# A change to a kernel

A Trainium2 kernel in Tile. Each change is traced through the code before it is run; then its result is given, and at the end why.

## The inputs

From the reference program:

~~~python
D_MODEL = 1024
BATCH = 1
SEQ = 256
DEPTH = 1
D_FF = 2816
EPS = 1e-6
N_HEADS_MLA = 16
QK_NOPE = 64
QK_ROPE = 32
QK_HEAD = QK_NOPE + QK_ROPE
V_HEAD = 64
Q_LORA = 384
KV_LORA = 256
ROPE_BASE = 10000.0
Q_BLOCK = 128
D_INNER = 2 * D_MODEL
SSM_HEAD_DIM = 64
SSM_HEADS = D_INNER // SSM_HEAD_DIM
SSM_GROUPS = 4
D_STATE = 128
CONV_WIDTH = 5
CHUNK = 128
XBC_DIM = D_INNER + 2 * SSM_GROUPS * D_STATE
IN_SPLITS = (Q_LORA, KV_LORA, QK_ROPE, D_INNER, XBC_DIM, SSM_HEADS, SSM_HEADS, D_MODEL, D_MODEL)
IN_DIM = sum(IN_SPLITS)
kernel_name = "hybrid_mla_bissd_macaron_block"
~~~

The reference program's inputs, by name, type and shape:

~~~text
x: float32 [1, 256, 1024]
positions: int32 [1, 256]
ffn1_norm: float32 [1, 1024]
ffn1_w_gate: float32 [1, 1024, 2816]
ffn1_w_up: float32 [1, 1024, 2816]
ffn1_w_down: float32 [1, 2816, 1024]
mix_norm: float32 [1, 1024]
w_in: float32 [1, 1024, 7904]
q_a_norm: float32 [1, 384]
w_q_b: float32 [1, 384, 1536]
kv_a_norm: float32 [1, 256]
w_kv_b: float32 [1, 256, 2048]
q_head_norm: float32 [1, 96]
k_head_norm: float32 [1, 96]
conv_w: float32 [1, 5, 1, 3072]
conv_b: float32 [1, 3072]
a_log_fwd: float32 [1, 32]
a_log_bwd: float32 [1, 32]
dt_bias_fwd: float32 [1, 32]
dt_bias_bwd: float32 [1, 32]
d_skip: float32 [1, 32]
ssm_norm: float32 [1, 2048]
w_attn_branch: float32 [1, 1024, 1024]
w_ssm_branch: float32 [1, 2048, 1024]
w_out: float32 [1, 1024, 1024]
ffn2_norm: float32 [1, 1024]
ffn2_w_gate: float32 [1, 1024, 2816]
ffn2_w_up: float32 [1, 1024, 2816]
ffn2_w_down: float32 [1, 2816, 1024]
~~~

## The kernel

This version passes the check below. Parts that the changes do not touch are left out, as marked.

~~~python
from contextlib import ExitStack
import numpy as np
import concourse.bass as bass
import concourse.tile as tile
from concourse import mybir
F32 = mybir.dt.float32
F32R = mybir.dt.float32r
I32 = mybir.dt.int32
AF = mybir.ActivationFunctionType
ALU = mybir.AluOpType
PSUM = bass.MemoryType.PSUM
P = 128
T = 256
DM = 1024
DFF = 2816
KD = DM // P
KF = DFF // P
EPS = 1e-6
RAWB, WB = 4, 4
NMM, NPL, NG = 3, 2, 3
EB, PRB, QKB = 4, 2, 2
PREF = (8, 10, 12, 14, 16, 18)
WPRI = 50
A0, DA = -0.0991, 0.1594
S0, DS, SF = 0.0193, 0.182, 0.896
F0, FS = 0.3821, 0.0646
NH = 16
HD = 96
NOPE = 64
ROPE = 32
HG = 2
NHG = NH // HG
G = 4
CW = 5
RHD = float(np.sqrt(HD))
PI = float(np.float32(np.pi))
V_F1, V_MIX, V_F2, V_QA, V_KVA, V_SSM, V_DSK, V_CW, V_CB = 0, 8, 16, 24, 27, 29, 45, 61, 181
V_N = 205
R_DTB, R_AL, R_GQ, R_GK, R_IF = 0, 64, 128, 224, 320
R_N = 336
C_ID, C_TF, C_TB, C_S1, C_S2 = 0, 128, 256, 384, 448
C_N = 480
def _parts(value, bits, n):
    out = []
    rest = value
    for _ in range(n - 1):
        e = np.floor(np.log2(abs(rest)))
        q = 2.0 ** (e - bits + 1)
        part = np.floor(rest / q) * q
        out.append(float(part))
        rest -= part
    out.append(float(np.float32(rest)))
    return out
def build(ctx, tc, A, out, dbg=None):
    nc = tc.nc
    V, S, TE = nc.vector, nc.scalar, nc.tensor
    dbg = dbg or {}
    def pool(name, bufs=1, **kw):
        return tc.tile_pool(name=name, bufs=bufs, **kw)
    cp = ctx.enter_context(pool("const"))
    rawp = ctx.enter_context(pool("raw", RAWB))
    wp = ctx.enter_context(pool("w", WB))
# ... lines 63 to 65 left out
    def dump(name, ap):
        if name in dbg:
            nc.sync.dma_start(dbg[name], ap)
    def copy(dst, src, scale=1.0):
        S.activation(dst, src, AF.Copy, scale=scale)
    def tt(dst, a, b, op):
        V.tensor_tensor(out=dst, in0=a, in1=b, op=op)
    def stt(dst, a, s, b, op0, op1):
        V.scalar_tensor_tensor(out=dst, in0=a, scalar=s, in1=b, op0=op0, op1=op1)
    def ts(dst, a, s1, s2, op0, op1=None):
        if op1 is None:
            V.tensor_scalar(out=dst, in0=a, scalar1=s1, scalar2=None, op0=op0)
        else:
            V.tensor_scalar(out=dst, in0=a, scalar1=s1, scalar2=s2, op0=op0, op1=op1)
    class Piece:
        def __init__(self, hi, lo):
            self.hi, self.lo = hi, lo
    def wload(src, sizes, pri=WPRI, pl=None, pool_lo=()):
        o = 0
        res = []
        for i, s in enumerate(sizes):
            raw = rawp.tile([P, 1088], F32, tag="raw", name="raw")
            nc.sync.dma_start(raw[:, :s], src[:, o:o + s])
            hi = (pl or wp).tile([P, 1024 if pl else 1088], F32R, tag="whi", name="whi")
            lo = (pl or wp).tile([P, 1024 if pl else 1088], F32R, tag="wlo", name="wlo")
            with tc.high_priority(pri):
                copy(hi[:, :s], raw[:, :s])
                if i in pool_lo:
                    nc.gpsimd.tensor_tensor(out=lo[:, :s], in0=raw[:, :s], in1=hi[:, :s], op=ALU.subtract)
                else:
                    tt(lo[:, :s], raw[:, :s], hi[:, :s], ALU.subtract)
            res.append(Piece(hi, lo))
            o += s
        return res
    def split(hi, lo, src, scale=None):
        if scale is None:
            copy(hi, src)
            tt(lo, src, hi, ALU.subtract)
        else:
            copy(hi, src, scale)
            stt(lo, src, scale, hi, ALU.mult, ALU.subtract)
    def wstat(ps, pieces, xs, k0, first, last):
        ks = [(pc, j) for pc, j0, n in pieces for j in range(j0, j0 + n)]
        for i, (pc, j) in enumerate(ks):
            w = slice(j * P, (j + 1) * P)
            xh, xl = xs[:, k0 + i, 0], xs[:, k0 + i, 1]
            TE.matmul(ps, pc.hi[:, w], xh, start=first and i == 0, stop=False)
            TE.matmul(ps, pc.hi[:, w], xl, start=False, stop=False)
            TE.matmul(ps, pc.lo[:, w], xh, start=False, stop=last and i == len(ks) - 1)
    def wstat2(ps, pieces, xs, k0, first, last):
        ks = [(pc, j) for pc, j0, n in pieces for j in range(j0, j0 + n)]
        for i, (pc, j) in enumerate(ks):
            w = slice(j * P, (j + 1) * P)
            a, b = first and i == 0, last and i == len(ks) - 1
            if not a:
                TE.matmul(ps[:, 0], pc.lo[:, w], xs[:, k0 + i, 0], start=False, stop=False)
            TE.matmul(ps, pc.hi[:, w], xs[:, k0 + i], start=a, stop=b)
            if a:
                TE.matmul(ps[:, 0], pc.lo[:, w], xs[:, k0 + i, 0], start=False, stop=False)
    def rsqrt(y, v, n):
        t = sm.tile([P, 8], I32, tag="rs_t", name="rs_t")[:, :n]
        a = sm.tile([P, 8], F32, tag="rs_a", name="rs_a")[:, :n]
        w = sm.tile([P, 8], F32, tag="rs_w", name="rs_w")[:, :n]
        ts(t, v.bitcast(I32), 1, None, ALU.logical_shift_right)
        ts(y.bitcast(I32), t, -1.0, float(0x5F3759DF), ALU.mult, ALU.add)
        ts(w, v, -0.5, None, ALU.mult)
        for _ in range(3):
            tt(a, y, y, ALU.mult)
            tt(a, a, w, ALU.mult)
            stt(y, a, 1.5, y, ALU.add, ALU.mult)
    vec = cp.tile([P, V_N], F32, name="vec")
    row = cp.tile([P, R_N], F32, name="row")
    cst = cp.tile([P, C_N], F32, name="cst")
    x = xp.tile([P, KD, T], F32, name="x")
    nc.scalar.dma_start(vec, A["vec"])
    nc.sync.dma_start(x[:, 0:2], A["xt"][:, 0:2])
    nc.scalar.dma_start(x[:, 2:4], A["xt"][:, 2:4])
    nc.scalar.dma_start(x[:, 4:8], A["xt"][:, 4:8])
    ident = cst[:, C_ID:C_ID + P]
    triF = cst[:, C_TF:C_TF + P]
    triB = cst[:, C_TB:C_TB + P]
    ones = cp.tile([P, P], F32, name="ones")
    V.memset(ones, 1.0)
    halfpi = cp.tile([P, 1], F32, name="halfpi")
    V.memset(halfpi, PI / 2)
    def token_sums(psp, sq, tag):
        ps = psp.tile([P, 512], F32, tag=tag, name="ps_sum")
        for t in range(2):
            TE.matmul(ps[:, t:t + 1], sq[:, t * P:(t + 1) * P], ones[:, 0:1], start=True, stop=True)
        return ps[:, 0:2]
    def token_rows(psp, r, tag):
        dg = sm.tile([P, 2, P], F32, tag="diag", name="diag", bufs=1)
        for t in range(2):
            ts(dg[:, t], ident, r[:, t:t + 1], None, ALU.mult)
        ps = psp.tile([P, 512], F32, tag=tag, name="ps_rows")
        TE.matmul(ps[:, :T], ones, dg.rearrange("p a b -> p (a b)"), start=True, stop=True)
        return ps[:, :T]
    def norm_rows(psp, sq, n, tag):
        v = sm.tile([P, 2], F32, tag="nv", name="nv")
        r = sm.tile([P, 2], F32, tag="nr", name="nr")
        ts(v, token_sums(psp, sq, tag), 1.0 / n, EPS, ALU.mult, ALU.add)
        rsqrt(r, v, 2)
        return token_rows(psp, r, tag)
    def xn_tiles():
        return xnp.tile([P, KD, 2, T], F32R, tag="xs", name="xs")
    class Norm:
        def __init__(self, vcol):
            self.xs = xn_tiles()
            self.vcol = vcol
            self.acc = sm.tile([P, T], F32, tag="nacc", name="nacc", bufs=1)
            self.n = 0
        def add(self, k):
            self.scale(k)
            self.square(k)
        def scale(self, k):
            g = vec[:, self.vcol + k:self.vcol + k + 1]
            split(self.xs[:, k, 0], self.xs[:, k, 1], x[:, k], g)
        def square(self, k):
            if self.n == 0:
                S.activation(self.acc, x[:, k], AF.Square)
            else:
                sq = sm.tile([P, T], F32, tag="nsq", name="nsq", bufs=1)
                S.activation(sq, x[:, k], AF.Square)
                tt(self.acc, self.acc, sq, ALU.add)
            self.n += 1
        def finish(self, psp, tag):
            R = sm.tile([P, T], F32, tag="R", name="R", bufs=1)
            copy(R, norm_rows(psp, self.acc, DM, tag))
            return R
    def ffn(norm, wgu, wd, after, hook=None):
        with ExitStack() as es:
            hp = es.enter_context(pool("h", reuse_waits="tile"))
            ev = es.enter_context(pool("ev", 3, reuse_waits="tile"))
            ps_mm = es.enter_context(pool("ps_f", 3, space=PSUM, reuse_waits="tile"))
            ps_r = es.enter_context(pool("ps_fr", 2, space=PSUM, reuse_waits="tile"))
            hs = hp.tile([P, KF, 2, T], F32R, name="hs")
            R = None
            for f in range(KF):
                ps = ps_mm.tile([P, 2, 2, T], F32, tag="mm", name="ps_gu")
# ... lines 205 to 217 left out
                if R is None:
                    R = norm.finish(ps_r, "r")
                gu = ev.tile([P, 2, T], F32, tag="gu", name="gu")
# ... lines 221 to 223 left out
                sg = ev.tile([P, T], F32, tag="sg", name="sg")
# ... lines 225 to 227 left out
            for d in range(KD):
                ps = ps_mm.tile([P, 2, 2, T], F32, tag="mm", name="ps_d")[:, 0]
                for c in range(2):
                    pcs = wload(wd[d, c], [768, 640])
                    wstat2(ps, [(pcs[0], 0, 6), (pcs[1], 0, 5)], hs, 11 * c, c == 0, c == 1)
                for i in range(2):
                    stt(x[:, d], ps[:, i], 0.5, x[:, d], ALU.mult, ALU.add)
                after(d)
    CCq = cp.tile([P, 2, ROPE], F32, name="CCq")
    SSq = cp.tile([P, 2, ROPE], F32, name="SSq")
    CCk = cp.tile([P, 2, ROPE], F32, name="CCk")
    SSk = cp.tile([P, 2, ROPE], F32, name="SSk")
    gqk = cp.tile([P, NOPE], F32, name="gqk")
    sel1 = cp.tile([P, 64], F32R, name="sel1")
    sel2 = cp.tile([P, 32], F32R, name="sel2")
    eye = cp.tile([P, P], F32R, name="eye")
    msk4 = cp.tile([P, 4, P], F32R, name="msk4")
    msk = (msk4[:, 2:4], msk4[:, 0:2], msk4[:, 1:3])
    aneg = cp.tile([P, 64], F32, name="aneg")
    def tables():
        H = ROPE // 2
        pos = sm.tile([P, 2], I32, tag="pos", name="pos", bufs=1)
        nc.sync.dma_start(pos, A["pos"])
        nc.sync.dma_start(row, A["row"])
        V.tensor_copy(sel1, cst[:, C_S1:C_S1 + 64])
        V.tensor_copy(sel2, cst[:, C_S2:C_S2 + 32])
        V.tensor_copy(eye, ident)
        ts(msk4[:, 0], ones, 1.0, 2.0 ** 100, ALU.subtract, ALU.mult)
        ts(msk4[:, 1], triB, 1.0, 2.0 ** 100, ALU.subtract, ALU.mult)
        ts(msk4[:, 2], triF, 1.0, 2.0 ** 100, ALU.subtract, ALU.mult)
        ts(msk4[:, 3], ones, 1.0, 2.0 ** 100, ALU.subtract, ALU.mult)
        posf = sm.tile([P, 2], F32, tag="posf", name="posf", bufs=1)
        V.tensor_copy(posf, pos)
        def tmp(name):
            return sm.tile([P, 2, H], F32, tag=name, name=name, bufs=1)
        r, n1, n2, s = tmp("rp_r"), tmp("rp_n1"), tmp("rp_n2"), tmp("rp_s")
        for t in range(2):
            ts(r[:, t], row[:, R_IF:R_IF + H], posf[:, t:t + 1], None, ALU.mult)
        MAGIC = 12582912.0
        big = _parts(2 * np.pi * 2.0 ** 14, 9, 6)
        one = _parts(2 * np.pi, 9, 4)
        ts(n1, r, 1.0 / (2 * np.pi * 2.0 ** 14), MAGIC, ALU.mult, ALU.add)
        ts(n1, n1, MAGIC, None, ALU.subtract)
        for c in big[:3]:
            stt(r, n1, -c, r, ALU.mult, ALU.add)
        ts(n2, r, 1.0 / (2 * np.pi), MAGIC, ALU.mult, ALU.add)
        ts(n2, n2, MAGIC, None, ALU.subtract)
        for c in one[:2]:
            stt(r, n2, -c, r, ALU.mult, ALU.add)
        for c in big[3:]:
            stt(r, n1, -c, r, ALU.mult, ALU.add)
        for c in one[2:]:
            stt(r, n2, -c, r, ALU.mult, ALU.add)
        ts(r, r, -3.1415925, 3.1415925, ALU.max, ALU.min)
        sin, cos = tmp("rp_sin"), tmp("rp_cos")
        S.activation(sin, r, AF.Sin)
        stt(s, r, -1.0, r, ALU.mult, ALU.max)
        S.activation(cos, s, AF.Sin, bias=halfpi, scale=-1.0)
        for CC, SS, g0, f in ((CCq, SSq, R_GQ + NOPE, 1.0), (CCk, SSk, R_GK + NOPE, RHD)):
            g1 = row[:, g0:g0 + H].unsqueeze(1).to_broadcast([P, 2, H])
            g2 = row[:, g0 + H:g0 + 2 * H].unsqueeze(1).to_broadcast([P, 2, H])
            stt(CC[:, :, 0:H], cos, f, g1, ALU.mult, ALU.mult)
            stt(CC[:, :, H:], cos, f, g2, ALU.mult, ALU.mult)
            stt(SS[:, :, 0:H], sin, -f, g2, ALU.mult, ALU.mult)
            stt(SS[:, :, H:], sin, f, g1, ALU.mult, ALU.mult)
        stt(gqk, row[:, R_GQ:R_GQ + NOPE], RHD, row[:, R_GK:R_GK + NOPE], ALU.mult, ALU.mult)
        dump("CCq", CCq)
        dump("SSq", SSq)
    n1 = Norm(V_F1)
    nm = Norm(V_MIX)
    pre_es = ctx.enter_context(ExitStack())
    first, pre = [], []
    def hook(f):
        if f == 0:
            nc.sync.dma_start(cst, A["cst"])
            for k in range(KD):
                n1.square(k)
        elif f == 3:
            tables()
        elif f in PREF:
            c, j = divmod(PREF.index(f), 2)
            if not first:
                pre.append(pre_es.enter_context(pool("pre", len(PREF), side="right")))
            first.extend(wload(A["w_in0"][c, :, 1024 * j:1024 * j + 1024], [1024], 0, pre[0]))
    ffn(n1, A["w_gu1"], A["w_d1"], lambda d: nm.add(d), hook)
    dump("x1", x)
    with ExitStack() as es:
        mp = es.enter_context(pool("mix", reuse_waits="tile"))
        m0_es = es.enter_context(ExitStack())
        m0 = m0_es.enter_context(pool("m0", reuse_waits="tile"))
        ps_mm = es.enter_context(pool("ps_mm", NMM, space=PSUM, reuse_waits="tile"))
        ps_pl = es.enter_context(pool("ps_pl", NPL, space=PSUM, reuse_waits="tile"))
        ps_g = es.enter_context(pool("ps_g", NG, space=PSUM, reuse_waits="tile"))
        def gbank(name):
            return ps_g.tile([P, 512], F32, tag="g", name=name)
        cqh = mp.tile([P, 3, T], F32R, name="cqh")
        cql = mp.tile([P, 3, T], F32R, name="cql")
        ckh = mp.tile([P, 2, T], F32R, name="ckh")
        ckl = mp.tile([P, 2, T], F32R, name="ckl")
        smt = m0.tile([P, 2, P], F32, name="smt")
        R = None
        craw = []
        for c in range(3):
            pcs, first = first[:2], first[2:]
            ps = ps_mm.tile([P, 2, T], F32, tag="mm", name="ps_in0")
            for j in range(2):
                wstat(ps[:, j], [(pcs[j], 0, KD)], nm.xs, 0, True, True)
            if R is None:
                R = nm.finish(ps_g, "g")
            cr = m0.tile([P, 2, T], F32, tag="cr", name="cr", bufs=3)
            tt(cr, ps, R.unsqueeze(1).to_broadcast([P, 2, T]), ALU.mult)
            craw += [cr[:, 0], cr[:, 1]]
        pre_es.close()
        ss = es.enter_context(pool("ssd", reuse_waits="tile", side="right"))
        xs = xn_tiles()
        for k in range(KD):
            xr = m0.tile([P, T], F32, tag="xr", name="xr", bufs=2)
            stt(xr, x[:, k], vec[:, V_MIX + k:V_MIX + k + 1], R, ALU.mult, ALU.mult)
            split(xs[:, k, 0], xs[:, k, 1], xr)
        def latent(src, hi, lo, vcol, n):
            acc = sm.tile([P, T], F32, tag="nacc", name="lacc", bufs=1)
            for i, s in enumerate(src):
                if i == 0:
                    S.activation(acc, s, AF.Square)
                else:
                    sq = sm.tile([P, T], F32, tag="nsq", name="lsq", bufs=1)
# ... lines 354 to 356 left out
            v = mp.tile([P, 2], F32, name=f"v_{vcol}", tag=f"v_{vcol}")
# ... lines 358 to 361 left out
        rk = mp.tile([P, 2], F32, name="rk")
        rsqrt(rk, vk, 2)
        hc = mp.tile([P, 2, 2], F32, name="hc")
# ... lines 365 to 370 left out
        H = ROPE // 2
        kr = mp.tile([P, 2, ROPE], F32, name="kr")
        krs = m0.tile([P, 2, ROPE], F32, name="krs")
        kss = mp.tile([P, 2], F32, name="kss")
        tt(krs, kpe, kpe, ALU.mult)
        V.tensor_reduce(out=kss, in_=krs, axis=mybir.AxisListType.X, op=ALU.add)
# ... lines 377 to 379 left out
        tt(kr, kr, krs, ALU.add)
        ts(hc[:, 1], kss, EPS * HD, None, ALU.add)
        u = m0.tile([P, 2, 64], F32, name="dt_u")
        e = m0.tile([P, 2, 64], F32, name="dt_e")
        dt = mp.tile([P, 2, 64], F32, name="dt")
        tt(u, smt[:, :, 0:64], row[:, R_DTB:R_DTB + 64].unsqueeze(1).to_broadcast([P, 2, 64]), ALU.add)
        stt(e, u, -1.0, u, ALU.mult, ALU.max)
        S.activation(e, e, AF.Exp, scale=-1.0)
        S.activation(aneg, row[:, R_AL:R_AL + 64], AF.Exp)
        q = m0.tile([P, 2, 64], F32, name="dt_q")
        ts(q, e, 2.0, None, ALU.add)
        V.reciprocal(out=q, in_=q)
        tt(e, e, q, ALU.mult)
        tt(q, e, e, ALU.mult)
        pl = m0.tile([P, 2, 64], F32, name="dt_p")
        ts(pl, q, 1.0 / 17.0, None, ALU.mult)
        for c in (15.0, 13.0, 11.0, 9.0, 7.0, 5.0, 3.0):
            stt(pl, pl, 1.0 / c, q, ALU.add, ALU.mult)
# ... lines 398 to 400 left out
        da = m0.tile([P, 2, 64], F32, name="da")
        stt(da, dt, -1.0, aneg.unsqueeze(1).to_broadcast([P, 2, 64]), ALU.mult, ALU.mult)
        dump("dt", dt)
        sgt = m0.tile([P, 2, P], F32, name="sgt")
        ts(sgt[:, 0], triF, 1.0, None, ALU.subtract)
        ts(sgt[:, 1], triB, 1.0, None, ALU.subtract)
        pa = gbank("ps_acs")
        for o, c, m in ((0, 0, sgt[:, 0]), (0, 1, triF), (32, 0, triB), (32, 1, sgt[:, 1])):
            TE.matmul(pa[:, c * 64 + o:c * 64 + o + 32], m, da[:, c, o:o + 32], start=True, stop=True)
        acs = mp.tile([P, 2, 64], F32, name="acs")
        V.tensor_copy(acs, pa[:, :P].rearrange("p (a b) -> p a b", a=2))
        nacs = mp.tile([P, 2, 64], F32, name="nacs")
        ts(nacs, acs, -1.0, None, ALU.mult)
        st1 = mp.tile([P, T], F32R, name="st1")
        st2 = mp.tile([P, T], F32R, name="st2")
        dup = m0.tile([P, 2, 2, P], F32, name="dup")
        for c in range(2):
            V.tensor_copy(dup[:, 0, c].rearrange("p (a b) -> p a b", a=2),
                          acs[:, c].unsqueeze(1).to_broadcast([P, 2, 64]))
            o = 32 * (1 - c)
            V.tensor_copy(dup[:, 1, c].rearrange("p (a b) -> p a b", a=4),
                          acs[:, c, o:o + 32].unsqueeze(1).to_broadcast([P, 4, 32]))
        pd = gbank("ps_dup")
        for i in range(2):
            for c in range(2):
                TE.transpose(pd[:, (2 * i + c) * P:(2 * i + c + 1) * P], dup[:, i, c], ident)
        copy(st1, pd[:, 0:T])
        tt(st1[64:128], pd[64:128, 0:T], st1[64:128], ALU.subtract)
        copy(st2, pd[:, T:2 * T])
        tt(st2[32:64], pd[32:64, T:2 * T], st2[32:64], ALU.subtract)
        dump("acs", acs)
        as_ = xn_tiles()
        ms = mp.tile([P, 8, 2, T], F32R, name="ms")
        mpb = mp.tile([P, 8, T], F32, name="mpb")
        m0_es.close()
        at_es = es.enter_context(ExitStack())
        at = at_es.enter_context(pool("attn", reuse_waits="tile"))
        def in_group(g):
            xz = []
            def pair(c):
                xc = ss.tile([P, 2, T], F32, tag="xz", name="xz", bufs=10)
                xz.append(xc)
                pcs = wload(A["w_in1"][g, c], [1024, 1024], pool_lo=(1,))
                ps = ps_mm.tile([P, 2, T], F32, tag="mm", name="ps_in1")
                for j in range(2):
                    wstat(ps[:, j], [(pcs[j], 0, KD)], xs, 0, True, True)
                for j in range(2 if c < 3 else 0):
                    i = 2 * c + j
                    ci = V_CW + (6 * g + i) * CW
                    cb = V_CB + 6 * g + i
                    S.activation(xc[:, j], ps[:, j], AF.Identity, bias=vec[:, cb:cb + 1],
                                 scale=vec[:, ci + 2:ci + 3])
                    for w in (0, 1, 3, 4):
                        s = w - 2
                        a0, a1 = max(0, -s), min(T, T - s)
                        stt(xc[:, j, a0:a1], ps[:, j, a0 + s:a1 + s], vec[:, ci + w:ci + w + 1],
                            xc[:, j, a0:a1], ALU.mult, ALU.add)
                if c >= 3:
                    last = S.activation(xc, ps, AF.Copy)
                if c == 4:
                    with tc.issue_after(last.ins), tc.high_priority():
                        for xc in xz:
                            S.activation(xc, xc, AF.Silu)
            return xz, [lambda c=c: pair(c) for c in range(5)]
        ends = [None, None]
        def attn_group(g):
            st = {}
            def proj():
                qs = at.tile([P, 2, HG * HD], F32, tag="qs", name="qs", bufs=1)
                kv = at.tile([P, 2, HG * P], F32, tag="kv", name="kv", bufs=2)
                (pw,) = wload(A["w_qkv"][g], [3 * HG * HD + 2 * HG * P])
                ko = 3 * HG * HD
                for t in range(2):
                    tk = slice(t * P, (t + 1) * P)
                    ps = gbank("ps_qkv")
                    pq, pk = ps[:, :HG * HD], ps[:, 256:256 + HG * P]
                    for k in range(3):
                        w = slice(k * HG * HD, (k + 1) * HG * HD)
                        TE.matmul(pq, cqh[:, k, tk], pw.hi[:, w], start=k == 0, stop=False)
                        TE.matmul(pq, cqh[:, k, tk], pw.lo[:, w], start=False, stop=False)
                        TE.matmul(pq, cql[:, k, tk], pw.hi[:, w], start=False, stop=k == 2)
                    for k in range(2):
                        w = slice(ko + k * HG * P, ko + (k + 1) * HG * P)
                        TE.matmul(pk, ckh[:, k, tk], pw.hi[:, w], start=k == 0, stop=False)
                        TE.matmul(pk, ckh[:, k, tk], pw.lo[:, w], start=False, stop=False)
                        TE.matmul(pk, ckl[:, k, tk], pw.hi[:, w], start=False, stop=k == 1)
                    copy(qs[:, t], pq)
                    copy(kv[:, t], pk, rk[:, t:t + 1])
                sq = at.tile([P, 512], F32, tag="pr", name="sq", bufs=PRB)[:, :2 * HG * HD].rearrange("p (t h d) -> p t h d", t=2, h=HG)
                v = at.tile([P, 2, 2, HG], F32, tag="hv", name="hv", bufs=2)
                r = at.tile([P, 2, 2, HG], F32, tag="hr", name="hr", bufs=2)
                q4 = qs.rearrange("p t (h d) -> p t h d", h=HG)
                k4 = kv[:, :, 0:HG * NOPE].rearrange("p t (h d) -> p t h d", h=HG)
                S.activation(sq, q4, AF.Square)
                V.tensor_reduce(out=v[:, 0], in_=sq, axis=mybir.AxisListType.X, op=ALU.add)
                S.activation(sq[:, :, :, :NOPE], k4, AF.Square)
                V.tensor_reduce(out=v[:, 1], in_=sq[:, :, :, :NOPE], axis=mybir.AxisListType.X, op=ALU.add)
                tt(v, v, hc.unsqueeze(3).to_broadcast([P, 2, 2, HG]), ALU.add)
                rsqrt(r.rearrange("p a b c -> p (a b c)"), v.rearrange("p a b c -> p (a b c)"), 4 * HG)
                qr = q4[:, :, :, NOPE:]
                m2 = at.tile([P, 2, HG, ROPE], F32, tag="m2", name="m2", bufs=1)
                b = [P, 2, HG, H]
                tt(m2[:, :, :, 0:H], qr[:, :, :, H:], SSq[:, :, 0:H].unsqueeze(2).to_broadcast(b), ALU.mult)
                tt(m2[:, :, :, H:], qr[:, :, :, 0:H], SSq[:, :, H:].unsqueeze(2).to_broadcast(b), ALU.mult)
                tt(qr, qr, CCq.unsqueeze(2).to_broadcast([P, 2, HG, ROPE]), ALU.mult)
                tt(qr, qr, m2, ALU.add)
                ka = at.tile([P, 2, HG, HD], F32, tag="ka", name="ka", bufs=1)
                kn = ka[:, :, :, :NOPE].rearrange("p t h d -> p (t h) d")
                tt(ka[:, :, :, :NOPE], k4, r[:, 1].unsqueeze(3).to_broadcast([P, 2, HG, NOPE]), ALU.mult)
                tt(kn, kn, gqk.unsqueeze(1).to_broadcast([P, 2 * HG, NOPE]), ALU.mult)
                tt(ka[:, :, :, NOPE:], kr.unsqueeze(2).to_broadcast([P, 2, HG, ROPE]),
                   r[:, 1].unsqueeze(3).to_broadcast([P, 2, HG, ROPE]), ALU.mult)
                rs = r[:, 0]
                st.update(qs=qs, kv=kv, ka=ka, rs=rs)
            def head(h):
# ... lines 516 to 520 left out
                qk = at.tile([P, 512], F32, tag="qk", name="qk", bufs=QKB)
# ... lines 522 to 526 left out
                mx = at.tile([P, 2], F32, tag="mx", name="mx", bufs=2)
# ... lines 528 to 530 left out
                pr = at.tile([P, 512], F32, tag="pr", name="pr", bufs=PRB).rearrange("p (a b) -> p a b", a=2)
                sm_ = at.tile([P, 2], F32, tag="sme", name="sme", bufs=2)
# ... lines 533 to 543 left out
                pT = at.tile([P, 2, T], F32, tag="pT", name="pT", bufs=2)
                copy(pT, pp.rearrange("p (a b) -> p a b", a=2))
                st[h] = pT
                if h % 2:
                    po = gbank("ps_o")
                    for kt in range(2):
                        for j in range(2):
                            hh_ = h - 1 + j
                            TE.matmul(po[64 * j:64 * j + 64, :T],
                                      kv[:, kt, HG * NOPE + hh_ * 64:HG * NOPE + (hh_ + 1) * 64],
                                      st[hh_][:, kt], start=kt == 0, stop=kt == 1)
                    i = g * HG // 2 + h // 2
                    split(as_[:, i, 0], as_[:, i, 1], po[:, :T])
            return [proj] + [lambda h=h: head(h) for h in range(HG)]
        def ssd_group(g, xz):
            st = {}
            def start():
                BT, CT = xz[0][:, 0], xz[0][:, 1]
                pc = gbank("ps_cb")
                for c in range(2):
                    TE.matmul(pc[:, c * T:(c + 1) * T], BT[:, c * P:(c + 1) * P], CT, start=True, stop=True)
                cb = ss.tile([P, 4, P], F32, tag="cb", name="cb", bufs=1)
                copy(cb, pc.rearrange("p (a b) -> p a b", a=4))
                cb = (cb[:, 0:2], cb[:, 2:4], cb[:, 0:4:3])
                st["cb"] = cb
                for c in range(2):
                    px = gbank("ps_xT")
                    for i in range(4):
                        TE.transpose(px[:, i * P:(i + 1) * P], xz[1 + i // 2][:, i % 2, c * P:(c + 1) * P], ident)
                    for d in range(2):
                        xd = ss.tile([P, 8, 64], F32, tag="xd", name="xd", bufs=4)
                        o = 32 * d + 8 * g
                        tt(xd, px.rearrange("p (h d) -> p h d", h=8),
                           dt[:, c, o:o + 8].unsqueeze(2).to_broadcast([P, 8, 64]), ALU.mult)
                        st[c, d] = xd
                st["y"] = ss.tile([P, 4, T], F32, tag="yg", name="yg", bufs=1)
            def pair(p):
                cb = st["cb"]
                M = []
                for i in range(3):
                    pp = ps_pl.tile([P, 2, T], F32, tag="pl", name="ps_pl")
                    E = ss.tile([P, 2, T], F32, tag="E", name="E", bufs=EB)
                    for j in range(2):
                        h = 8 * g + 2 * p + j
                        lh = sel1[:, 32 * i + h:32 * i + h + 1] if i < 2 else sel2[:, h:h + 1]
                        TE.matmul(pp[:, j], eye, msk[i], start=True, stop=False)
                        TE.matmul(pp[:, j], lh.to_broadcast([P, P]), st1 if i < 2 else st2, start=False, stop=True)
                    for j in range(2):
                        h = 8 * g + 2 * p + j
                        if i < 2:
                            o = 32 * i + h
                            ends[1] = S.activation(E[:, j], pp[:, j], AF.Exp, bias=nacs[:, i, o:o + 1])
                        else:
                            S.activation(E[:, j, 0:P], pp[:, j, 0:P], AF.Exp, bias=nacs[:, 0, 32 + h:33 + h])
                            ends[1] = S.activation(E[:, j, P:T], pp[:, j, P:T], AF.Exp, bias=nacs[:, 1, h:h + 1])
                    E4 = E.rearrange("p j (a b) -> p j a b", a=2)
                    tt(E4, E4, cb[i].unsqueeze(1).to_broadcast([P, 2, 2, P]), ALU.mult)
                    M.append(E)
                py = gbank("ps_y")
                plan = ((0, 0, 0, 0, T), (1, 1, 1, 0, T), (0, 1, 2, 0, P), (1, 0, 2, P, T))
                for n, (c, d, i, a, b) in enumerate(plan):
                    for j in range(2):
                        hh_ = 2 * p + j
                        TE.matmul(py[64 * j:64 * j + 64, a:b], st[c, d][:, hh_], M[i][:, j, a:b],
                                  start=n == 0, stop=n == 3)
                y = st["y"][:, p]
                dc = V_DSK + 4 * g + p
                stt(y, xz[1 + p // 2][:, p % 2], vec[:, dc:dc + 1], py[:, :T], ALU.mult, ALU.add)
                tt(y, y, xz[3 + p // 2][:, p % 2], ALU.mult)
            def finish():
                y = st["y"]
                sq = [ss.tile([P, 2, T], F32, tag="E", name="ysq", bufs=EB) for _ in range(2)]
                for i in range(2):
                    S.activation(sq[i], y[:, 2 * i:2 * i + 2], AF.Square)
                tt(sq[0], sq[0], sq[1], ALU.add)
                tt(sq[0][:, 0], sq[0][:, 0], sq[0][:, 1], ALU.add)
                pr = norm_rows(ps_g, sq[0][:, 0], 512.0, "g")
                for i in range(4):
                    sc = V_SSM + 4 * g + i
                    stt(y[:, i], y[:, i], vec[:, sc:sc + 1], pr, ALU.mult, ALU.mult)
                o = 4 * (g % 2)
                split(ms[:, o:o + 4, 0], ms[:, o:o + 4, 1], y)
                dump(f"m{g}", y)
            return [start] + [lambda p=p: pair(p) for p in range(4)] + [finish]
        def branch(b, c):
            pcs = wload(A["w_sb"][b, c], [1024, 1024], pool_lo=(1,))
            if b == 0:
                return halves(mpb[:, 2 * c:2 * c + 2], pcs, ms)
            ps = ps_mm.tile([P, 2, T], F32, tag="mm", name="ps_sb")
            for j in range(2):
                wstat(ps[:, j], [(pcs[j], 0, 8)], ms, 0, True, True)
            d = mpb[:, 2 * c:2 * c + 2]
            tt(d, d, ps, ALU.add)
        def halves(dst, pcs, xs):
            for j in range(2):
                ps = ps_mm.tile([P, 2, T], F32, tag="mm", name="ps_half")
                wstat2(ps, [(pcs[j], 0, 8)], xs, 0, True, True)
                copy(dst[:, j], ps[:, 1])
                tt(dst[:, j], ps[:, 0], dst[:, j], ALU.add)
        xz, units = in_group(0)
        for u_ in units:
            u_()
        gt = [None] * 8
        def gates(c):
            gt[c] = ss.tile([P, 2, T], F32, tag="xz", name="gt", bufs=10)
            pcs = wload(A["w_in2"][c], [1024, 1024], pool_lo=(1,))
            halves(gt[c], pcs, xs)
        plan = []
        def put(key, unit):
            plan.append((key, len(plan), unit))
        heads = [u_ for g in range(NHG) for u_ in attn_group(g)]
        for i, u_ in enumerate(heads):
            put(A0 + DA * i, u_)
        for g in range(G):
            for i, u_ in enumerate(ssd_group(g, xz)):
                put(g + (S0 + DS * i if i < 5 else SF), u_)
            if g + 1 < G:
                xz, fill = in_group(g + 1)
                if g == 2:
                    fill = fill + [lambda c=c: branch(0, c) for c in range(4)]
            else:
                fill = [lambda c=c: gates(c) for c in range(8)]
            for i, u_ in enumerate(fill):
                put(g + F0 + FS * i / len(fill), u_)
        for _, _, u_ in sorted(plan, key=lambda z: z[:2]):
            u_()
        with tc.issue_after(ends[0].ins), tc.issue_after(ends[1].ins):
            for c in range(8):
                S.activation(gt[c], gt[c], AF.Sigmoid)
        for c in range(4):
            pcs = wload(A["w_ab"][c], [1024, 1024])
            ps = ps_mm.tile([P, 2, T], F32, tag="mm", name="ps_ab")
# ... lines 676 to 688 left out
        for c in range(4):
            pcs = wload(A["w_o"][c], [1024, 1024])
            ps = ps_mm.tile([P, 2, T], F32, tag="mm", name="ps_o2")
# ... lines 692 to 698 left out
def _tiles(w):
    k, m = w.shape
    return w.reshape(k // P, P, m // P, P).transpose(2, 1, 0, 3)
def _pairs(t):
    n, p, k, m = t.shape
    return np.ascontiguousarray(t.reshape(n // 2, 2, p, k, m).transpose(0, 2, 1, 3, 4)).reshape(n // 2, p, 2 * k * m)
def _cols(v):
    return np.asarray(v).reshape(-1, P).T
# ... lines 707 to 720 left out
def prepare(inputs):
    I = {k: np.asarray(v) for k, v in inputs.items()}
    w = {k: v[0] for k, v in I.items() if k not in ("x", "positions")}
    B = {}
# ... lines 725 to 749 left out
    B["w_in2"] = _pairs(_tiles(win[:, ogt:ogt + 2 * DM]))
# ... lines 751 to 755 left out
    B["w_sb"] = np.stack([_pairs(_tiles(sb[:1024])), _pairs(_tiles(sb[1024:]))])
# ... lines 757 to 768 left out
def kernel(**inputs):
    import concourse.bacc as bacc
    from concourse.bass_utils import run_bass_kernel_spmd
    B = prepare(inputs)
    nc = bacc.Bacc("TRN2", target_bir_lowering=False, num_devices=1)
    A = {k: nc.dram_tensor(f"in_{k}", a.shape, mybir.dt.from_np(a.dtype), kind="ExternalInput").ap()
         for k, a in B.items()}
    o = nc.dram_tensor("out_0", (P, KD, T), F32, kind="ExternalOutput").ap()
# ... lines 777 to 783 left out
~~~

## The check

Each version is built for the chip and then run in the instruction-level simulator with its race detector on. The run must end, and the outputs must be finite and agree with the reference within bounds. A version can fail by a data race, a semaphore race, a deadlock, NaN or inf, wrong values, a read of memory that it has not written, or a refusal by the build. The simulator fills memory that was never written with NaN and refuses most reads of bytes that still belong to an earlier tile. Tile gives a tile its slot at its first write; tiles of one tag take their slots in the order in which the code first writes them, while other ready work may be reordered; a deadlock over slots is found when the kernel is built.

## Change 1, to the kernel above

~~~diff
--- before.py
+++ after.py
@@ -17,13 +17,21 @@
 KF = DFF // P
 EPS = 1e-6
 RAWB, WB = 4, 4
-NMM, NPL, NG = 3, 2, 3
-EB, PRB, QKB = 4, 2, 2
+NMM = 4
+NG = 8 - NMM
+EB, PRB, QKB = 6, 2, 2
 PREF = (8, 10, 12, 14, 16, 18)
-WPRI = 50
-A0, DA = -0.0991, 0.1594
-S0, DS, SF = 0.0193, 0.182, 0.896
-F0, FS = 0.3821, 0.0646
+WPRI = 30
+A0 = -0.0991
+DA = 0.1594
+S0 = 0.0868
+DS = 0.182
+SF = 0.896
+PLO = (1,)
+LA = 0.182
+LC = 0.05
+F0 = 0.2457
+FS = 0.7
 NH = 16
 HD = 96
 NOPE = 64
@@ -84,10 +92,10 @@
         o = 0
         res = []
         for i, s in enumerate(sizes):
-            raw = rawp.tile([P, 1088], F32, tag="raw", name="raw")
+            raw = rawp.tile([P, 1024], F32, tag="raw", name="raw")
             nc.sync.dma_start(raw[:, :s], src[:, o:o + s])
-            hi = (pl or wp).tile([P, 1024 if pl else 1088], F32R, tag="whi", name="whi")
-            lo = (pl or wp).tile([P, 1024 if pl else 1088], F32R, tag="wlo", name="wlo")
+            hi = (pl or wp).tile([P, 1024], F32R, tag="whi", name="whi")
+            lo = (pl or wp).tile([P, 1024], F32R, tag="wlo", name="wlo")
             with tc.high_priority(pri):
                 copy(hi[:, :s], raw[:, :s])
                 if i in pool_lo:
@@ -135,7 +143,7 @@
             stt(y, a, 1.5, y, ALU.add, ALU.mult)
     vec = cp.tile([P, V_N], F32, name="vec")
     row = cp.tile([P, R_N], F32, name="row")
-    cst = cp.tile([P, C_N], F32, name="cst")
+    cst = cp.tile([P, C_S1], F32, name="cst")
     x = xp.tile([P, KD, T], F32, name="x")
     nc.scalar.dma_start(vec, A["vec"])
     nc.sync.dma_start(x[:, 0:2], A["xt"][:, 0:2])
@@ -238,24 +246,13 @@
     CCk = cp.tile([P, 2, ROPE], F32, name="CCk")
     SSk = cp.tile([P, 2, ROPE], F32, name="SSk")
     gqk = cp.tile([P, NOPE], F32, name="gqk")
-    sel1 = cp.tile([P, 64], F32R, name="sel1")
-    sel2 = cp.tile([P, 32], F32R, name="sel2")
-    eye = cp.tile([P, P], F32R, name="eye")
-    msk4 = cp.tile([P, 4, P], F32R, name="msk4")
-    msk = (msk4[:, 2:4], msk4[:, 0:2], msk4[:, 1:3])
+    scr = tc.dram_tile([32, 6, P], F32, name="scr")
     aneg = cp.tile([P, 64], F32, name="aneg")
     def tables():
         H = ROPE // 2
         pos = sm.tile([P, 2], I32, tag="pos", name="pos", bufs=1)
         nc.sync.dma_start(pos, A["pos"])
         nc.sync.dma_start(row, A["row"])
-        V.tensor_copy(sel1, cst[:, C_S1:C_S1 + 64])
-        V.tensor_copy(sel2, cst[:, C_S2:C_S2 + 32])
-        V.tensor_copy(eye, ident)
-        ts(msk4[:, 0], ones, 1.0, 2.0 ** 100, ALU.subtract, ALU.mult)
-        ts(msk4[:, 1], triB, 1.0, 2.0 ** 100, ALU.subtract, ALU.mult)
-        ts(msk4[:, 2], triF, 1.0, 2.0 ** 100, ALU.subtract, ALU.mult)
-        ts(msk4[:, 3], ones, 1.0, 2.0 ** 100, ALU.subtract, ALU.mult)
         posf = sm.tile([P, 2], F32, tag="posf", name="posf", bufs=1)
         V.tensor_copy(posf, pos)
         def tmp(name):
@@ -299,7 +296,7 @@
     first, pre = [], []
     def hook(f):
         if f == 0:
-            nc.sync.dma_start(cst, A["cst"])
+            nc.sync.dma_start(cst, A["cst"][:, :C_S1])
             for k in range(KD):
                 n1.square(k)
         elif f == 3:
@@ -316,7 +313,6 @@
         m0_es = es.enter_context(ExitStack())
         m0 = m0_es.enter_context(pool("m0", reuse_waits="tile"))
         ps_mm = es.enter_context(pool("ps_mm", NMM, space=PSUM, reuse_waits="tile"))
-        ps_pl = es.enter_context(pool("ps_pl", NPL, space=PSUM, reuse_waits="tile"))
         ps_g = es.enter_context(pool("ps_g", NG, space=PSUM, reuse_waits="tile"))
         def gbank(name):
             return ps_g.tile([P, 512], F32, tag="g", name=name)
@@ -381,7 +377,7 @@
         ts(hc[:, 1], kss, EPS * HD, None, ALU.add)
         u = m0.tile([P, 2, 64], F32, name="dt_u")
         e = m0.tile([P, 2, 64], F32, name="dt_e")
-        dt = mp.tile([P, 2, 64], F32, name="dt")
+        dt = m0.tile([P, 2, 64], F32, name="dt")
         tt(u, smt[:, :, 0:64], row[:, R_DTB:R_DTB + 64].unsqueeze(1).to_broadcast([P, 2, 64]), ALU.add)
         stt(e, u, -1.0, u, ALU.mult, ALU.max)
         S.activation(e, e, AF.Exp, scale=-1.0)
@@ -409,25 +405,25 @@
             TE.matmul(pa[:, c * 64 + o:c * 64 + o + 32], m, da[:, c, o:o + 32], start=True, stop=True)
         acs = mp.tile([P, 2, 64], F32, name="acs")
         V.tensor_copy(acs, pa[:, :P].rearrange("p (a b) -> p a b", a=2))
-        nacs = mp.tile([P, 2, 64], F32, name="nacs")
-        ts(nacs, acs, -1.0, None, ALU.mult)
-        st1 = mp.tile([P, T], F32R, name="st1")
-        st2 = mp.tile([P, T], F32R, name="st2")
-        dup = m0.tile([P, 2, 2, P], F32, name="dup")
+        dup = m0.tile([P, 2, 2, 64], F32, name="dup")
+        V.tensor_copy(dup, acs.unsqueeze(2).to_broadcast([P, 2, 2, 64]))
+        pd = gbank("ps_dup")
         for c in range(2):
-            V.tensor_copy(dup[:, 0, c].rearrange("p (a b) -> p a b", a=2),
-                          acs[:, c].unsqueeze(1).to_broadcast([P, 2, 64]))
-            o = 32 * (1 - c)
-            V.tensor_copy(dup[:, 1, c].rearrange("p (a b) -> p a b", a=4),
-                          acs[:, c, o:o + 32].unsqueeze(1).to_broadcast([P, 4, 32]))
-        pd = gbank("ps_dup")
-        for i in range(2):
-            for c in range(2):
-                TE.transpose(pd[:, (2 * i + c) * P:(2 * i + c + 1) * P], dup[:, i, c], ident)
-        copy(st1, pd[:, 0:T])
-        tt(st1[64:128], pd[64:128, 0:T], st1[64:128], ALU.subtract)
-        copy(st2, pd[:, T:2 * T])
-        tt(st2[32:64], pd[32:64, T:2 * T], st2[32:64], ALU.subtract)
+            TE.transpose(pd[:, c * P:(c + 1) * P], dup[:, c].rearrange("p a b -> p (a b)"), ident)
+        acsT = m0.tile([P, T], F32, name="acsT")
+        copy(acsT[0:64], pd[0:64, 0:T])
+        for d in range(2):
+            a = acsT[32 * d:32 * d + 32].rearrange("p (a b) -> p a b", a=2)
+            o = 4 - 4 * d
+            nc.scalar.dma_start(scr[:, o:o + 2], a)
+            nc.scalar.dma_start(scr[:, 2 + d], a[:, 1 - d])
+        nl = mp.tile([P, 2, 64], F32, name="nl")
+        ts(u, dt, 2.0 ** -120, None, ALU.max)
+        S.activation(nl, u, AF.Ln)
+        S.activation(e, nl, AF.Exp, scale=-1.0)
+        tt(e, e, u, ALU.mult)
+        stt(nl, e, -1.0, nl, ALU.add, ALU.add)
+        tt(nl, nl, acs, ALU.subtract)
         dump("acs", acs)
         as_ = xn_tiles()
         ms = mp.tile([P, 8, 2, T], F32R, name="ms")
@@ -435,12 +431,13 @@
         m0_es.close()
         at_es = es.enter_context(ExitStack())
         at = at_es.enter_context(pool("attn", reuse_waits="tile"))
+        silu = {}
         def in_group(g):
             xz = []
             def pair(c):
                 xc = ss.tile([P, 2, T], F32, tag="xz", name="xz", bufs=10)
                 xz.append(xc)
-                pcs = wload(A["w_in1"][g, c], [1024, 1024], pool_lo=(1,))
+                pcs = wload(A["w_in1"][g, c], [1024, 1024], pool_lo=PLO)
                 ps = ps_mm.tile([P, 2, T], F32, tag="mm", name="ps_in1")
                 for j in range(2):
                     wstat(ps[:, j], [(pcs[j], 0, KD)], xs, 0, True, True)
@@ -460,7 +457,7 @@
                 if c == 4:
                     with tc.issue_after(last.ins), tc.high_priority():
                         for xc in xz:
-                            S.activation(xc, xc, AF.Silu)
+                            silu[g] = S.activation(xc, xc, AF.Silu)
             return xz, [lambda c=c: pair(c) for c in range(5)]
         ends = [None, None]
         def attn_group(g):
@@ -468,8 +465,7 @@
             def proj():
                 qs = at.tile([P, 2, HG * HD], F32, tag="qs", name="qs", bufs=1)
                 kv = at.tile([P, 2, HG * P], F32, tag="kv", name="kv", bufs=2)
-                (pw,) = wload(A["w_qkv"][g], [3 * HG * HD + 2 * HG * P])
-                ko = 3 * HG * HD
+                pw, pv = wload(A["w_qkv"][g], [3 * HG * HD, 2 * HG * P])
                 for t in range(2):
                     tk = slice(t * P, (t + 1) * P)
                     ps = gbank("ps_qkv")
@@ -480,10 +476,10 @@
                         TE.matmul(pq, cqh[:, k, tk], pw.lo[:, w], start=False, stop=False)
                         TE.matmul(pq, cql[:, k, tk], pw.hi[:, w], start=False, stop=k == 2)
                     for k in range(2):
-                        w = slice(ko + k * HG * P, ko + (k + 1) * HG * P)
-                        TE.matmul(pk, ckh[:, k, tk], pw.hi[:, w], start=k == 0, stop=False)
-                        TE.matmul(pk, ckh[:, k, tk], pw.lo[:, w], start=False, stop=False)
-                        TE.matmul(pk, ckl[:, k, tk], pw.hi[:, w], start=False, stop=k == 1)
+                        w = slice(k * HG * P, (k + 1) * HG * P)
+                        TE.matmul(pk, ckh[:, k, tk], pv.hi[:, w], start=k == 0, stop=False)
+                        TE.matmul(pk, ckh[:, k, tk], pv.lo[:, w], start=False, stop=False)
+                        TE.matmul(pk, ckl[:, k, tk], pv.hi[:, w], start=False, stop=k == 1)
                     copy(qs[:, t], pq)
                     copy(kv[:, t], pk, rk[:, t:t + 1])
                 sq = at.tile([P, 512], F32, tag="pr", name="sq", bufs=PRB)[:, :2 * HG * HD].rearrange("p (t h d) -> p t h d", t=2, h=HG)
@@ -562,71 +558,71 @@
                 pc = gbank("ps_cb")
                 for c in range(2):
                     TE.matmul(pc[:, c * T:(c + 1) * T], BT[:, c * P:(c + 1) * P], CT, start=True, stop=True)
-                cb = ss.tile([P, 4, P], F32, tag="cb", name="cb", bufs=1)
-                copy(cb, pc.rearrange("p (a b) -> p a b", a=4))
-                cb = (cb[:, 0:2], cb[:, 2:4], cb[:, 0:4:3])
+                cb = ss.tile([P, 6, P], F32, tag="cb", name="cb", bufs=1)
+                pc4 = pc.rearrange("p (a b) -> p a b", a=4)
+                copy(cb[:, 0:6:5], pc4[:, 2:0:-1])
+                for i, j, m in ((1, 3, triB), (2, 3, triF), (3, 0, triB), (4, 0, triF)):
+                    tt(cb[:, i], pc4[:, j], m, ALU.mult)
                 st["cb"] = cb
                 for c in range(2):
                     px = gbank("ps_xT")
                     for i in range(4):
                         TE.transpose(px[:, i * P:(i + 1) * P], xz[1 + i // 2][:, i % 2, c * P:(c + 1) * P], ident)
-                    for d in range(2):
-                        xd = ss.tile([P, 8, 64], F32, tag="xd", name="xd", bufs=4)
-                        o = 32 * d + 8 * g
-                        tt(xd, px.rearrange("p (h d) -> p h d", h=8),
-                           dt[:, c, o:o + 8].unsqueeze(2).to_broadcast([P, 8, 64]), ALU.mult)
-                        st[c, d] = xd
+                    st[c] = ss.tile([P, 8, 64], F32, tag="xt", name="xt", bufs=4)
+                    copy(st[c], px.rearrange("p (h d) -> p h d", h=8))
                 st["y"] = ss.tile([P, 4, T], F32, tag="yg", name="yg", bufs=1)
+            def decays(p):
+                for h in range(8 * g + 2 * p, 8 * g + 2 * p + 2):
+                    E = ss.tile([P, 6, P], F32, tag="E", name="E", bufs=EB)
+                    nc.gpsimd.dma_start(E, scr[h].unsqueeze(0).to_broadcast([P, 6, P]))
+                    for i, (c, w) in enumerate(((1, 32 + h), (1, h), (0, 32 + h), (0, h))):
+                        nc.gpsimd.tensor_scalar(out=E[:, 1 + i], in0=E[:, 1 + i], scalar1=acs[:, c, w:w + 1],
+                                                scalar2=None, op0=ALU.min)
+                    st["E", h] = E
+            def weights(p):
+                cb = st["cb"]
+                for h in range(8 * g + 2 * p, 8 * g + 2 * p + 2):
+                    E = st["E", h]
+                    with tc.issue_after(silu[g].ins):
+                        for a, n, c, w in ((0, 2, 1, 32 + h), (2, 1, 1, h), (3, 1, 0, 32 + h), (4, 2, 0, h)):
+                            ends[1] = S.activation(E[:, a:a + n], E[:, a:a + n], AF.Exp, bias=nl[:, c, w:w + 1])
+                    tt(E, E, cb, ALU.mult)
+                    tt(E[:, 1:5:3], E[:, 1:5:3], E[:, 2:4], ALU.add)
             def pair(p):
-                cb = st["cb"]
-                M = []
-                for i in range(3):
-                    pp = ps_pl.tile([P, 2, T], F32, tag="pl", name="ps_pl")
-                    E = ss.tile([P, 2, T], F32, tag="E", name="E", bufs=EB)
+                M = [st["E", 8 * g + 2 * p + j].rearrange("p a b -> p (a b)") for j in range(2)]
+                py = gbank("ps_y")
+                for c in range(2):
                     for j in range(2):
-                        h = 8 * g + 2 * p + j
-                        lh = sel1[:, 32 * i + h:32 * i + h + 1] if i < 2 else sel2[:, h:h + 1]
-                        TE.matmul(pp[:, j], eye, msk[i], start=True, stop=False)
-                        TE.matmul(pp[:, j], lh.to_broadcast([P, P]), st1 if i < 2 else st2, start=False, stop=True)
-                    for j in range(2):
-                        h = 8 * g + 2 * p + j
-                        if i < 2:
-                            o = 32 * i + h
-                            ends[1] = S.activation(E[:, j], pp[:, j], AF.Exp, bias=nacs[:, i, o:o + 1])
-                        else:
-                            S.activation(E[:, j, 0:P], pp[:, j, 0:P], AF.Exp, bias=nacs[:, 0, 32 + h:33 + h])
-                            ends[1] = S.activation(E[:, j, P:T], pp[:, j, P:T], AF.Exp, bias=nacs[:, 1, h:h + 1])
-                    E4 = E.rearrange("p j (a b) -> p j a b", a=2)
-                    tt(E4, E4, cb[i].unsqueeze(1).to_broadcast([P, 2, 2, P]), ALU.mult)
-                    M.append(E)
-                py = gbank("ps_y")
-                plan = ((0, 0, 0, 0, T), (1, 1, 1, 0, T), (0, 1, 2, 0, P), (1, 0, 2, P, T))
-                for n, (c, d, i, a, b) in enumerate(plan):
-                    for j in range(2):
-                        hh_ = 2 * p + j
-                        TE.matmul(py[64 * j:64 * j + 64, a:b], st[c, d][:, hh_], M[i][:, j, a:b],
-                                  start=n == 0, stop=n == 3)
+                        TE.matmul(py[64 * j:64 * j + 64, :T], st[c][:, 2 * p + j], M[j][:, 2 * T * (1 - c):2 * T * (1 - c) + T],
+                                  start=c == 0, stop=c == 1)
                 y = st["y"][:, p]
                 dc = V_DSK + 4 * g + p
                 stt(y, xz[1 + p // 2][:, p % 2], vec[:, dc:dc + 1], py[:, :T], ALU.mult, ALU.add)
                 tt(y, y, xz[3 + p // 2][:, p % 2], ALU.mult)
             def finish():
                 y = st["y"]
-                sq = [ss.tile([P, 2, T], F32, tag="E", name="ysq", bufs=EB) for _ in range(2)]
+                sq = [ss.tile([P, 6, P], F32, tag="E", name="ysq", bufs=EB)[:, 0:4].rearrange("p a b -> p (a b)") for _ in range(2)]
                 for i in range(2):
-                    S.activation(sq[i], y[:, 2 * i:2 * i + 2], AF.Square)
+                    S.activation(sq[i], y[:, 2 * i:2 * i + 2].rearrange("p a b -> p (a b)"), AF.Square)
                 tt(sq[0], sq[0], sq[1], ALU.add)
-                tt(sq[0][:, 0], sq[0][:, 0], sq[0][:, 1], ALU.add)
-                pr = norm_rows(ps_g, sq[0][:, 0], 512.0, "g")
+                tt(sq[0][:, 0:T], sq[0][:, 0:T], sq[0][:, T:], ALU.add)
+                pr = norm_rows(ps_g, sq[0][:, 0:T], 512.0, "g")
                 for i in range(4):
                     sc = V_SSM + 4 * g + i
                     stt(y[:, i], y[:, i], vec[:, sc:sc + 1], pr, ALU.mult, ALU.mult)
                 o = 4 * (g % 2)
                 split(ms[:, o:o + 4, 0], ms[:, o:o + 4, 1], y)
                 dump(f"m{g}", y)
-            return [start] + [lambda p=p: pair(p) for p in range(4)] + [finish]
+            def at(i):
+                return g + S0 + DS * i
+            put(at(0), start)
+            for p in range(4):
+                put(at(1 + p) - LA, lambda p=p: decays(p))
+                put(at(1 + p), lambda p=p: weights(p))
+                put(at(1 + p) + LC, lambda p=p: pair(p))
+            put(g + SF, finish)
         def branch(b, c):
-            pcs = wload(A["w_sb"][b, c], [1024, 1024], pool_lo=(1,))
+            pcs = wload(A["w_sb"][b, c], [1024, 1024], pool_lo=PLO)
             if b == 0:
                 return halves(mpb[:, 2 * c:2 * c + 2], pcs, ms)
             ps = ps_mm.tile([P, 2, T], F32, tag="mm", name="ps_sb")
@@ -646,7 +642,7 @@
         gt = [None] * 8
         def gates(c):
             gt[c] = ss.tile([P, 2, T], F32, tag="xz", name="gt", bufs=10)
-            pcs = wload(A["w_in2"][c], [1024, 1024], pool_lo=(1,))
+            pcs = wload(A["w_in2"][c], [1024, 1024], pool_lo=PLO)
             halves(gt[c], pcs, xs)
         plan = []
         def put(key, unit):
@@ -655,8 +651,7 @@
         for i, u_ in enumerate(heads):
             put(A0 + DA * i, u_)
         for g in range(G):
-            for i, u_ in enumerate(ssd_group(g, xz)):
-                put(g + (S0 + DS * i if i < 5 else SF), u_)
+            ssd_group(g, xz)
             if g + 1 < G:
                 xz, fill = in_group(g + 1)
                 if g == 2:
~~~

### Trace

1. The diff, hunk by hunk.
- Constants: NMM=4, NG=4, EB=6, new S0, LA, LC, F0, and FS=0.7 (was 0.0646).
- `wload`: raw, whi, wlo narrowed to 1024 columns.
- `cst` cut to 384 columns; sel1, sel2, eye, msk4 removed; DRAM tile `scr` [32,6,128] added.
- `ps_pl` removed; `dt` moves to `m0`.
- `acsT` stored to `scr` by four DMAs; `nl` is new.
- `silu[g]` recorded; `w_qkv` loaded as pieces of 576 and 512.
- `ssd_group`: `cb` gets six blocks, tag "xt" replaces "xd", units `decays`, `weights`, `pair` on tag "E".
- Plan keys come from `put` inside `ssd_group`.

2. Space. PSUM: `ps_mm` tiles [P,2,T] f32 are 2 KiB, so 4+4=8 banks. SBUF: E grows from 8 KiB to 18 KiB, cb by 1 KiB. Savings: the three weight tags 3 KiB, msk4/eye/sel about 2.9 KiB, cst 0.4 KiB, st1/st2 2 KiB, dt 0.5 KiB. Net growth is about 2 KiB. Pools at lines 63 to 65 are left out, so the total cannot be formed.

3. `wload` sizes. 576, 512, 768, 640 and 1024 fit 1024. `pv` begins at column 576, the old `ko`. The sizes in the left-out ffn lines are not printed. `dt` is read only by `da` and `ts(u, dt, ...)`, both before `m0_es.close()`.

4. `scr` contents. `acsT` row r, block c holds `acs[:, c, r]`; r<32 is forward. d=0: scr[4:6]=(F c0, F c1), scr[2]=F c1. d=1: scr[0:2]=(B c0, B c1), scr[3]=B c0. All six blocks are written. The min pairs block 1 with (1,32+h), 2 with (1,h), 3 with (0,32+h), 4 with (0,h): each matches its contents. Unclamped block 0 is B c0 minus B c1, block 5 is F c1 minus F c0; the zero point sits at the chunk boundary (`sgt`), so both exponents are at most 0. No overflow arises.

5. `cb`. pc4 block index is 2*(s chunk)+(t chunk). cb0=pc4[2] (s1,t0), cb5=pc4[1] (s0,t1), blocks 1,2 from pc4[3], blocks 3,4 from pc4[0]. `E[:, 1:5:3] += E[:, 2:4]` adds 2 into 1 and 3 into 4. `pair` c=0 reads columns 512:768 (blocks 4,5), c=1 reads 0:256 (blocks 0,1). The arithmetic agrees. GpSimd touches SBUF only. The j=0 and j=1 groups of `py` lie in different quadrants.

6. Plan keys relative to g. start 0.0868; decays 0.0868, 0.2688, 0.4508, 0.6328; weights 0.2688, 0.4508, 0.6328, 0.8148; pair 0.3188, 0.5008, 0.6828, 0.8648; finish 0.896. Five fills: 0.2457+0.14i = 0.2457, 0.3857, 0.5257, 0.6657, 0.8057. For g=2, nine fills at step 0.0778: in_group at 0.2457 to 0.5568, `branch(0,c)` at 0.6346 to 0.868. For g=3, gates at step 0.0875: 0.2457, 0.3332, 0.4207, 0.5082, 0.5957, 0.6832, 0.7707, 0.8582.

7. Is `silu[g]` set before `weights`? `silu[g+1]` is set in the fifth fill, at most g+0.8057, ahead of g+1.2688. `ms` is read by branch until 2.868 and overwritten by finish at 2.896; code order holds.

8. Tag "E", six slots. decays(p) waits for the tiles of p-3; decays(3) at 0.6328 needs pair(0) at 0.3188. finish needs pair(1)'s. decays(0) of the next group needs pair(2)'s. Every release precedes its reuse. Tag "xt", four slots, two per group, closes likewise.

9. Tag "xz", ten slots, five per group. Group g holds five: xz0 is released after start, xz1 and xz3 after pair(1), xz2 and xz4 after pair(3). For g≤2 the five fills take the slots of group g-1, all free. For g=3: free are five slots plus xz0 = gt0..gt5. gt6 (0.7707) and gt7 (0.8582) need xz1, xz3, released by pair(1) at 0.5008. By count this fits without pair(3). In the passing code gates sat at 0.382 to 0.439 with pairs at 0.201, 0.383, 0.565: gt6 there came before no blocking pair except one already earlier (pair(1) at 0.383). The new order is no tighter.

10. Can the Silu block form a cycle? The Silus of group g+1 follow `last` on ScalarE. `weights` of group g+1 is issued after `silu[g+1]`, which needs all five fills of g+1; these need `ps_mm`, weight slots and xz slots released by group g-1 and g. None depends on group g+1's weights. Weight tiles wait on whi/wlo slots (4 each); proj now takes two, and its matmuls need a "g" bank. In code order every bank and slot is released by earlier code, so the code order is itself a legal schedule. Slots of one tag go in code order, so reordering cannot take a slot out of turn.

11. Sigmoids: `issue_after(ends[0])`, `issue_after(ends[1])`. `ends[1]` is the last Exp of weights(3) of group 3, at 3.8148; it needs decays(3), which needs E slots from pair(0). No gate sigmoid is in that chain. `ends[0]` is set in left-out lines.

12. GpSimd neighbours. In code order the E DMA, which waits for a slot, comes ahead of `lo` subtracts of later `wload`s on GpSimd. The slot is freed by pair(p-3), earlier in code than both, whose matmuls need no later weights if issued in near code order; all engine queues come from one ordering by the scheduler, so no cross-queue cycle follows. The min ops read E after the DMA; Tile tracks the tile. A repeated DMA source is allowed by the Trainium skill, DMA page; the last dim is 768 contiguous floats over 128 descriptors.

13. `scr` ordering: written by `nc.scalar.dma_start`, read by `nc.gpsimd.dma_start`. The Trainium skill, DMA page, says only a completion wait orders them. `scr` comes from `tc.dram_tile`, a Tile-owned tile, so its access history supplies the wait. The name `at` inside `ssd_group` is a local function; `attn_group` still sees the pool.

14. Operand legality. `pc4[:, 2:0:-1]` is a PSUM read with step -128 elements inside one bank, an element step along the partition. `nl`: `dt` clamped at 2^-120; Ln about -83, Exp(83) about 1e36, finite; one Newton step corrects Ln. `min` then Exp with bias ln dt - acs gives at most dt, finite before masking. The Ln table's range at extreme inputs is not stated by the Trainium skill; ordinary dt values lie far inside.

15. Weighing. No fault follows from the printed lines. The riskiest new access is the GpSimd broadcast read of `scr`, closed by `scr = tc.dram_tile(...)` and by the four stores covering all six blocks. Residual risks rank: SBUF space or an operand refusal at build, then a slot deadlock. The version is forecast to pass.

Verdict before the run: it passes the check (chance of passing: 66 in 100).

### Result

The version passed the check.

## Why change 1 passed

A near version produced NaN or inf:

~~~text
NonfiniteError: dt.float32@rows_2879_set:[[512, 128], [1, 256]]_acted has 7914 nonfinite elements, 24.151611328125%
~~~

From that version to this one (the hunks that bear on the fault; 4 others are left out):

~~~diff
--- before.py
+++ after.py
@@ -408,5 +414,8 @@
         copy(acsT[0:64], pd[0:64, 0:T])
         for d in range(2):
-            nc.scalar.dma_start(scr[:, d], acsT[32 * d:32 * d + 32])
+            a = acsT[32 * d:32 * d + 32].rearrange("p (a b) -> p a b", a=2)
+            o = 4 - 4 * d
+            nc.scalar.dma_start(scr[:, o:o + 2], a)
+            nc.scalar.dma_start(scr[:, 2 + d], a[:, 1 - d])
         nl = mp.tile([P, 2, 64], F32, name="nl")
         ts(u, dt, 2.0 ** -120, None, ALU.max)
@@ -565,26 +574,25 @@
             def decays(p):
                 for h in range(8 * g + 2 * p, 8 * g + 2 * p + 2):
-                    row_ = ss.tile([P, 2 * T], F32, tag="rows", name="rows", bufs=RB)
-                    nc.gpsimd.dma_start(row_, scr[h].rearrange("a b -> (a b)").unsqueeze(0).to_broadcast([P, 2 * T]))
-                    st["row", h] = row_
+                    E = ss.tile([P, 6, P], F32, tag="E", name="E", bufs=EB)
+                    nc.gpsimd.dma_start(E, scr[h].unsqueeze(0).to_broadcast([P, 6, P]))
+                    for i, (c, w) in enumerate(((1, 32 + h), (1, h), (0, 32 + h), (0, h))):
+                        nc.gpsimd.tensor_scalar(out=E[:, 1 + i], in0=E[:, 1 + i], scalar1=acs[:, c, w:w + 1],
+                                                scalar2=None, op0=ALU.min)
+                    st["E", h] = E
             def weights(p):
                 cb = st["cb"]
                 for h in range(8 * g + 2 * p, 8 * g + 2 * p + 2):
-                    E = ss.tile([P, 3 * T], F32, tag="E", name="E", bufs=EB)
-                    row_ = st["row", h]
+                    E = st["E", h]
                     with tc.issue_after(silu[g].ins):
-                        for a, n, b, c, w in ((0, T, 0, 0, h), (T, T, T, 1, 32 + h),
-                                              (2 * T, P, T, 0, 32 + h), (2 * T + P, P, P, 1, h)):
-                            ends[1] = S.activation(E[:, a:a + n], row_[:, b:b + n], AF.Exp, bias=nl[:, c, w:w + 1])
-                    stt(E, E, 3e38, cb, ALU.min, ALU.mult)
-                    E6 = E.rearrange("p (a b) -> p a b", a=6)
-                    tt(E6[:, 0:4:3], E6[:, 0:4:3], E6[:, 4:6], ALU.add)
-                    st["E", h] = E
+                        for a, n, c, w in ((0, 2, 1, 32 + h), (2, 1, 1, h), (3, 1, 0, 32 + h), (4, 2, 0, h)):
+                            ends[1] = S.activation(E[:, a:a + n], E[:, a:a + n], AF.Exp, bias=nl[:, c, w:w + 1])
+                    tt(E, E, cb, ALU.mult)
+                    tt(E[:, 1:5:3], E[:, 1:5:3], E[:, 2:4], ALU.add)
             def pair(p):
-                M = [st["E", 8 * g + 2 * p + j] for j in range(2)]
+                M = [st["E", 8 * g + 2 * p + j].rearrange("p a b -> p (a b)") for j in range(2)]
                 py = gbank("ps_y")
                 for c in range(2):
                     for j in range(2):
-                        TE.matmul(py[64 * j:64 * j + 64, :T], st[c][:, 2 * p + j], M[j][:, c * T:(c + 1) * T],
+                        TE.matmul(py[64 * j:64 * j + 64, :T], st[c][:, 2 * p + j], M[j][:, 2 * T * (1 - c):2 * T * (1 - c) + T],
                                   start=c == 0, stop=c == 1)
                 y = st["y"][:, p]
~~~

The weak place is the Exp over the four diagonal decay blocks. In the masked triangle, `acs[t] - acs[s]` is positive and can overflow fp32. The kernel before the change added the `msk` term of -2^100 ahead of the Exp, and the change removes it.

The new guard is `tensor_scalar(out=E[:, 1 + i], ..., scalar1=acs[:, c, w:w + 1], op0=ALU.min)` in `decays`. It caps each entry of blocks 1 to 4 at `acs[s]`, so with the bias `nl` the result is at most `dt`. The stores `scr[:, 2 + d]` give each block its own copy to clamp. Blocks 0 and 5 need no cap, because `sgt` puts the zero at the chunk boundary.

The near version ran Exp on unclamped `row_` and clamped only afterwards, in `stt(E, E, 3e38, cb, ALU.min, ALU.mult)`. The message names `rows` with pattern `[[512, 128], [1, 256]]`, one of the two T-wide Exps, likely the first. Its 7914 of 32768 elements is just under one strict triangle, 128·127/2 = 8128.

The deciding rule comes from the check and the message: an inf counts where the activation produces it, whatever follows. Whether the late clamp would give right values on the chip: not run.

The trace in hindsight. Steps 4 and 14 decided it: `min` precedes Exp, bounding the result by `dt`. Step 15 ranked the `scr` read riskiest, while the near run points to the overflow.

Steps 8 and 12 say "the tiles of p-3" and "freed by pair(p-3)". That holds for p=3 alone. `finish` takes two slots, so decays(0), (1) and (2) follow the previous group's pair(2), pair(3) and finish. All come earlier in the code, so the conclusion stands.

Step 12 calls the last dim of the E load 768 floats. In `to_broadcast([P, 6, P])` it is 128, with six such rows adjoining, so its count of 128 descriptors is not shown either. Step 3 omits `dump("dt", dt)` from the reads of `dt`; it too comes before `m0_es.close()`.

Step 4's signs rest on the unprinted `triF` and `triB`, step 11 on left-out `ends[0]`. Steps 12 and 13 guess builder behaviour. The pass settles SBUF space, operand legality, slot deadlock and `scr` ordering for the build and simulator.

To carry over. When a change replaces an additive mask ahead of an Exp with a multiplicative mask after it, check that the exponent in the masked region is clamped before the activation. A clamp on the result still leaves an inf in the activation's output.
